# A change to a kernel

A Trainium2 kernel in raw Bass for eight cores. Each change is traced through the code before it is run; then its result is given, and at the end why.

## The inputs

From the reference program:

~~~python
D_MODEL = 1024
BATCH = 8
SEQ = 2048
DEPTH = 1
PLE_DIM = 256
D_FF = 2816
CONV_CH = 512
CONV_K = 3
SSM_WIDTH = 512
SSM_GROUP = 16
SSM_GROUPS = SSM_WIDTH // SSM_GROUP
SSM_STATE = 64
ALPHA = (2.0 * DEPTH) ** 0.25
BETA = (8.0 * DEPTH) ** -0.25
LN_EPS = 1e-5
IN_COLS = 3 * CONV_CH + SSM_WIDTH + 2 * D_MODEL
def setup_inputs(seed: int = 0) -> dict:
    key = jax.random.key(seed)
    ks = jax.random.split(key, 40)
    f32 = jnp.float32
    nrm = lambda k, shape, s: (jax.random.normal(k, shape, f32) * s)
    L = DEPTH
    def gain(k):
        return 1.0 + nrm(k, (L, D_MODEL), 0.01)
    def bias(k, n=D_MODEL):
        return nrm(k, (L, n), 0.01)
    n_idx = jnp.arange(SSM_STATE, dtype=f32)
    lam_re = -0.5 + nrm(ks[20], (L, SSM_GROUPS, SSM_STATE), 0.01)
    lam_im = math.pi * n_idx[None, None, :] + nrm(ks[21], (L, SSM_GROUPS, SSM_STATE), 0.01)
    log_step = jax.random.uniform(ks[22], (L, SSM_GROUPS), f32,
                                  math.log(0.001), math.log(0.1))
    return {
        "x": jax.random.normal(ks[0], (BATCH, SEQ, D_MODEL), f32),
        "p": jax.random.normal(ks[1], (DEPTH, BATCH, SEQ, PLE_DIM), f32),
        "ffn1_w_in": nrm(ks[2], (L, D_MODEL, 2 * D_FF), D_MODEL ** -0.5),
        "ffn1_w_out": nrm(ks[3], (L, D_FF, D_MODEL), BETA * D_FF ** -0.5),
        "ln1_g": gain(ks[4]),
        "ln1_b": bias(ks[5]),
        "mix_w_in": nrm(ks[6], (L, D_MODEL, IN_COLS), D_MODEL ** -0.5),
        "conv_w": nrm(ks[7], (L, CONV_K, CONV_CH), CONV_K ** -0.5),
        "conv_b": bias(ks[8], CONV_CH),
        "conv_w_out": nrm(ks[9], (L, CONV_CH, D_MODEL), BETA * CONV_CH ** -0.5),
        "ssm_lam_re": lam_re,
        "ssm_lam_im": lam_im,
        "ssm_log_step": log_step,
        "ssm_b_re": nrm(ks[23], (L, SSM_GROUPS, SSM_STATE, SSM_GROUP), (2.0 * SSM_GROUP) ** -0.5),
        "ssm_b_im": nrm(ks[24], (L, SSM_GROUPS, SSM_STATE, SSM_GROUP), (2.0 * SSM_GROUP) ** -0.5),
        "ssm_c_re": nrm(ks[25], (L, SSM_GROUPS, SSM_GROUP, SSM_STATE), (2.0 * SSM_STATE) ** -0.5),
        "ssm_c_im": nrm(ks[26], (L, SSM_GROUPS, SSM_GROUP, SSM_STATE), (2.0 * SSM_STATE) ** -0.5),
        "ssm_d": nrm(ks[27], (L, SSM_GROUPS, SSM_GROUP), 1.0),
        "ssm_w_glu": nrm(ks[28], (L, SSM_WIDTH, 2 * D_MODEL), BETA * SSM_WIDTH ** -0.5),
        "mix_w_out": nrm(ks[29], (L, D_MODEL, D_MODEL), BETA * D_MODEL ** -0.5),
        "ln2_g": gain(ks[10]),
        "ln2_b": bias(ks[11]),
        "ffn2_w_in": nrm(ks[12], (L, D_MODEL, 2 * D_FF), D_MODEL ** -0.5),
        "ffn2_w_out": nrm(ks[13], (L, D_FF, D_MODEL), BETA * D_FF ** -0.5),
        "ln3_g": gain(ks[14]),
        "ln3_b": bias(ks[15]),
        "ple_w_in": nrm(ks[16], (L, PLE_DIM, D_MODEL), BETA * PLE_DIM ** -0.5),
        "ple_w_gate": nrm(ks[17], (L, D_MODEL, D_MODEL), D_MODEL ** -0.5),
        "ln4_g": gain(ks[18]),
        "ln4_b": bias(ks[19]),
    }
~~~

## The kernel

This version passes the check below. Parts that the changes do not touch are left out, as marked.

~~~python
import math
from contextlib import ExitStack
import numpy as np
import concourse.bass as bass
import concourse.mybir as mybir
from concourse.bass_utils import run_bass_kernel_spmd
F32 = mybir.dt.float32
BF16 = mybir.dt.bfloat16
U8 = mybir.dt.uint8
AF = mybir.ActivationFunctionType
ALU = mybir.AluOpType
D = 1024
SEQ = 2048
DFF = 2816
NF = DFF // 128
NJ = NF // 2
PLE = 256
ALPHA = 2.0 ** 0.25
EPS = 1e-5
NCORES = 8
PT_AFTER = (32, 33, 34, 35)
CAST_AFTER = (33, 34, 35)
TP_AFTER = (37, 39, 41, 42)
PRE = 4
ROT_BEHIND = (1, 4, 6, 7)
CAST_BEHIND = {0: 3, 1: 4, 2: 5, 4: 6, 5: 7}
MERGE = [(ft, th) for ft in (2, 3, 0, 1, 4, 5, 6, 7) for th in range(2)]
MERGE_N = {u: i for i, u in enumerate(MERGE)}
WCH = [(0, 6), (6, 12), (12, 17), (17, 22)]
KB = 1024
def chunk_of(k):
    return [i for i, (a, b) in enumerate(WCH) if a <= k < b][0]
def mixer_order():
    def cc(ct):
        return [("cc", ct, th) for th in range(2)]
    def cb(ct):
        return [("cb", ct, th) for th in range(2)]
    def gx(ft):
        return [("gx", ft, th) for th in range(2)]
    def gc(ft):
        return [("gc", ft, th) for th in range(2)]
    def su(a, b):
        return [("su", s) for s in range(a, b)]
    def half(th):
        return [("cc", 0, th), ("cc", 1, th)]
# ... lines 46 to 50 left out
    for ft, th in MERGE:
        out += [("gs", ft, th), ("ga", ft, th)]
    return out
CCN = {k[1:]: i for i, k in enumerate([k for k in mixer_order() if k[0] == "cc"])}
def units(m, st):
    n = 4 + st
    return [(f, th) for th in range(2) for f in range(n)] + [(f, th) for f in range(n, NF) for th in range(2)]
UNITS = {(m, st): units(m, st) for m in range(2) for st in range(2)}
UN = {(m, st) + u: i for m, st in UNITS for i, u in enumerate(UNITS[m, st])}
def psum_order():
    out = []
    def unit(m, st, i):
        out.append(("f", m, st) + UNITS[m, st][i])
        if m == 0 and st == 0 and i in PT_AFTER:
            out.append(("pt", PT_AFTER.index(i)))
        if m == 0 and st == 0 and i in TP_AFTER:
            out.append(("tp", TP_AFTER.index(i)))
# ... lines 68 to 95 left out
PSN = {k: i for i, k in enumerate(psum_order())}
ONE_BANK = ("su", "cb", "ut", "st", "gx", "ga", "t")
def banks_of_uses():
    out, last, seen, b = {}, {}, [0] * 8, 0
    for k in psum_order():
        n = 1 if k[0] in ONE_BANK or k[0] == "gc" and k[2] < PRE else 2
        if b + n > 8:
            b = 0
        out[k] = (b, seen[b], [p for p in {last[i]: 0 for i in range(b, b + n) if i in last}])
        seen[b] += 1
        last.update((i, k) for i in range(b, b + n))
        b = (b + n) % 8
    return out
BANKS = banks_of_uses()
def weight_order():
    out = []
    for m in range(2):
        a, b, c = ((0, 1, 2), (1, 0, 2))[m]
        if m == 0:
            out += [(("f", 0, 0, j), j % 3) for j in range(NJ)]
        else:
            out += [(("f", 1, 0, j), (0, 3, 2, 1)[j] if j < 4 else (0, 2, 1)[(j - 4) % 3]) for j in range(NJ)]
        out += [(("cc", m, 0), c), (("su", m), a), (("cb", m), b), (("cc", m, 1), c)]
        out += [(("gc", m, 0), a), (("gc", m, 1), c), (("gc", m, 2), b), (("gc", m, 3), a)]
# ... lines 120 to 123 left out
WSLOT = dict(weight_order())
WKEYS = [k for k, _ in weight_order()]
WN = {k: [j for j in WKEYS if WSLOT[j] == WSLOT[k]].index(k) for k in WKEYS}
FWN = {k: [j for j in WKEYS if WSLOT[j] == WSLOT[k] and j[0] == "f"].index(k) for k in WKEYS if k[0] == "f"}
# ... lines 128 to 134 left out
    if key[0] == "cb":
        return ("cb", key[1], 3, 1)
    if key[0] == "gc":
        return ("gc", key[1], 2 * key[2] + 1, 1)
    if key[0] == "gs":
        return ("ga", key[1], 2 * key[2] + 1, 1)
    return ("pg", key[1], 7)
LN_SEQ = [{"o": (k[1], 2 * k[-2]), "mo": (k[1], 1), "pe": (k[1], 3)}[k[0]] + (k[-1],)
          for k in psum_order() if k[0] in ("o", "mo", "pe")]
LN_N = {k: i for i, k in enumerate(LN_SEQ)}
def tile_no(m, ln, s):
    return LN_N[m, ln, s]
def build_program():
    nc = bass.Bass("TRN2", target_bir_lowering=False)
    es = ExitStack()
    def din(name, shape):
        return nc.dram_tensor(name, list(shape), F32, kind="ExternalInput").ap()
    x_d = din("x", (SEQ, D))
    xt_d = din("x_t", (2, 2, 128, 4096))
    pt_d = din("p_t", (2, 128, 2048))
    wi_d = [din("ffn%d_w_in" % i, (NJ, 128, 4096)) for i in (1, 2)]
    wo_d = [din("ffn%d_w_out" % i, (128, NF, D)) for i in (1, 2)]
    lng_d = [din("ln%d_g" % i, (1, D)) for i in range(1, 5)]
    lnb_d = [din("ln%d_b" % i, (1, D)) for i in range(1, 5)]
    mcc_d = din("mix_w_cc_ch", (2, 128, 4096))
# ... lines 160 to 170 left out
    cs_d = nc.dram_tensor("phasors", [128, 2, 16, 128], F32).ap()
    out_d = nc.dram_tensor("out", [SEQ, D], F32, kind="ExternalOutput").ap()
    OFF = {}
    cur = 0
    for name, nbytes in (("X", 32 * KB), ("XT", 16 * KB), ("GB", 8 * KB), ("R1", 44 * KB), ("R2", 44 * KB),
                         ("R3", 24 * KB), ("S5C", 24 * KB), ("MISC", 16000)):
        OFF[name] = cur
        cur += nbytes
    arena = es.enter_context(nc.sbuf_tensor("arena", [128, cur], U8))
    def view(off, dtype, shape):
        n = 1
        for s in shape:
            n *= s
        a = arena[:, off:off + n * (4 if dtype == F32 else 2)].bitcast(dtype)
        if len(shape) == 1:
            return a
        names = " ".join("d%d" % i for i in range(len(shape)))
        kw = {"d%d" % i: shape[i] for i in range(len(shape) - 1)}
        return a.rearrange("p (%s) -> p %s" % (names, names), **kw)
    mo = OFF["MISC"]
    def misc(shape, dtype=F32):
        nonlocal mo
        n = 1
        for s in shape:
            n *= s
        v = view(mo, dtype, shape)
        mo = (mo + n * (4 if dtype == F32 else 2) + 63) // 64 * 64
        return v
    R1o, R2o = OFF["R1"], OFF["R2"]
    X = view(OFF["X"], F32, [8, 1024])
    XT = view(OFF["XT"], BF16, [8, 1024])
    GB = view(OFF["GB"], F32, [2, 1024])
    H = view(R1o, BF16, [NF, 1024])
    WOUT = view(R2o, BF16, [NF, 1024])
    WS = [view(OFF["R3"] + 8 * KB * i, BF16, [4096]) for i in range(3)] + [view(R2o + 36 * KB, BF16, [4096])]
    WS8 = [w.rearrange("p (k c) -> p k c", k=8) for w in WS]
    TOEP = view(OFF["S5C"], BF16, [32, 128])
    PT = view(OFF["S5C"] + 8 * KB, BF16, [32, 2, 64])
    QB = view(OFF["S5C"] + 16 * KB, BF16, [16, 2, 128])
    CSP = view(OFF["S5C"], F32, [2, 16, 129])
    IDF = misc([128])
    IDB = misc([128], BF16)
    XBo = mo
    MASK4 = misc([512])
    PWR = misc([2, 16, 8])
    mo = max(mo, XBo + 4 * KB)
    XB = [view(XBo + 2 * KB * i, BF16, [1024]) for i in range(2)]
    CW = misc([4, 4])
    VH = misc([2, 4, 2])
    SC = misc([16, 2])
    RHO = misc([16])
    P128 = misc([2, 16])
    CT = misc([2, 16, 2])
    DSK = misc([32])
    LNS = [misc([6]) for _ in range(2)]
    HALFPI = misc([1])
    ZZ1o = mo
    SM = misc([22, 16])
    PW = misc([2, 16, 9])
    mo = ZZ1o + 4160
    TO = mo
    TMPA = [misc([512]) for _ in range(2)]
# ... lines 233 to 235 left out
    MHALF = misc([1])
    ZEROS = misc([128], BF16)
    assert mo <= OFF["MISC"] + 16000
    GBs = view(OFF["GB"], F32, [6, 16, 16])
    PN = view(OFF["X"], F32, [16, 2, 128])
    QN = view(OFF["X"] + 16 * KB, F32, [16, 2, 128])
    PNB = view(OFF["X"] + 16 * KB, BF16, [16, 2, 128])
    TMASK = view(OFF["X"] + 24 * KB, F32, [2, 4, 128])
    TA = view(R2o, F32, [16, 128])
    (LR, LI, LS, DT, AA, TH, MAG, ZR, ZI, T1, T2, T3, T4,
     AR, DEN, WR, WI, ER, NI, IR, II) = [SM[:, i, :] for i in range(21)]
    CS = view(R1o, F32, [2, 16, 128])
    SU4 = view(R1o + 16 * KB, BF16, [32, 8, 16])
    UT = view(R1o + 24 * KB, BF16, [32, 128])
    V = view(R1o + 32 * KB, F32, [16, 2, 128])
    TR = [view(R1o + 48 * KB + 4 * KB * i, F32, [4, 2, 128]) for i in range(2)]
    SBF = view(R1o + 56 * KB, BF16, [16, 2, 128])
    CBZ = view(R1o + 64 * KB, BF16, [4, 1024])
    VV = [view(R1o + 72 * KB + 5 * KB * i, F32, [10, 128]) for i in range(2)]
    ZZ = [view(R1o + 82 * KB, F32, [8, 128]), view(ZZ1o, F32, [8, 128])]
    M1 = [view(o, F32, [1024]) for o in [R1o + 16 * KB, R1o + 20 * KB, OFF["GB"], OFF["GB"] + 4 * KB] +
          [R1o + 72 * KB + 4 * KB * i for i in range(4)]]
    WMO = view(R1o, BF16, [8, 1024])
    MT = [view(R1o + 24 * KB + 4 * KB * i, F32, [2, 512]) for i in range(2)]
    MG = view(R1o + 32 * KB, BF16, [8, 1024])
    STM = view(R1o + 48 * KB, BF16, [8, 512])
    ST_ = view(R1o + 56 * KB, BF16, [4, 1024])
    HF = view(R1o, F32, [NF, 512])
    WPI, PTT = [H[:, 6:22, 128 * i:128 * i + 128].rearrange("p (k a) c -> p k a c", k=2) for i in range(2)]
    GB4 = [HF[:, 6:22, 64 * i:64 * i + 64] for i in (2, 3)]
    EEp = [view(ZZ1o, F32, [16, 64]), HF[:, 6:22, 256:320]]
    T0 = view(TO, F32, [1024])
    JUNK = view(ZZ1o, BF16, [1024])
    T_LN = [[T0, T0], [view(R1o + o * KB, F32, [1024]) for o in (16, 20)], [T0, T0]]
    PSALL = es.enter_context(nc.psum_tensor("psall", [128, 4096], F32))
    def bank(key, h=0):
        b = BANKS[key][0] + h
        return PSALL[:, 512 * b:512 * b + 512]
    def pair(key):
        b = BANKS[key][0]
        return PSALL[:, 512 * b:512 * b + 1024]
    def sem(name):
        return es.enter_context(nc.semaphore(name))
    s_full = sem("psum_full")
    s_free = [sem("psum_free%d" % i) for i in range(8)]
    s_x = [sem("x_loaded%d" % i) for i in range(8)]
    s_out = [sem("out_stored%d" % i) for i in range(8)]
    s_gb = sem("gb_loaded")
    s_gb4 = sem("gb4_loaded")
    s_p = sem("p_loaded")
    s_wpi = sem("ple_w_in_loaded")
    s_xt = [sem("xt_loaded%d" % i) for i in range(2)]
    s_xt_k = sem("xt_second_half_loaded")
    s_last = sem("last_half_tile_done")
    s_ws = [sem("weights%d" % i) for i in range(4)]
    s_wb = [sem("second_weights%d" % i) for i in range(4)]
    s_wo = [sem("wout%d" % i) for i in range(4)]
    s_wmo = sem("wmo")
    s_par = sem("lam_loaded")
    s_bc = sem("bc_loaded")
    s_cs = [sem("phasors_stored"), sem("phasors_loaded")]
    s_pw = sem("scratch_free")
    s_const = sem("constants")
    s_idf = sem("masks")
    s_v = sem("dve_steps")
    s_a = sem("act_steps")
    s_sq = sem("square_done")
    s_var = sem("variance_done")
    s_z4 = sem("ple_sum_done")
    s_rstd = sem("rstd_done")
    s_vs = sem("mixer_variance_scaled")
    s_y = sem("ln_done")
    s_xb = sem("xb_cast")
    s_ptan = sem("pro_act")
    s_ptdv = sem("pro_dve")
    s_tm = sem("mixer_tmp")
    s_sbf = sem("sbf_done")
    s_silu = sem("silu_done")
    s_sig = sem("sigmoid_done")
    s_conv = sem("conv_done")
    s_z0 = sem("conv_first_term")
    def full(eng, key):
        eng.wait_ge(s_full, PSN[key] + 1)
    def free(ins, key):
        ins.then_inc(s_free[BANKS[key][0]], 1)
    def wait_freed(eng, key):
        eng.wait_ge(s_free[BANKS[key][0]], BANKS[key][1] + 1)
    x_v = x_d.rearrange("(m c s) d -> m c s d", m=2, s=8)
    o_v = out_d.rearrange("(m c s) d -> m c s d", m=2, s=8)
    def sp_program(sp):
# ... lines 326 to 332 left out
        for m in range(2):
            for ln in range(3):
# ... lines 335 to 341 left out
                elif ln == 2:
                    sp.wait_ge(s_y, tile_no(m, 1, 7) + 1)
                elif m == 1:
                    sp.wait_ge(s_y, tile_no(0, 2, 7) + 1)
                else:
                    sp.wait_ge(s_ptdv, 2)
# ... lines 348 to 364 left out
            for s in range(8):
                a = 0
                if m == 1 and s == 7:
                    a = 512
                    sp.wait_ge(s_last, 1)
                    sp.dma_start(out=o_v[m, :, s, 0:a], in_=X[:, s, 0:a]).then_inc(s_out[s], 16)
                sp.wait_ge(s_y, tile_no(m, 3, s) + 1)
                sp.dma_start(out=o_v[m, :, s, a:1024], in_=X[:, s, a:1024]).then_inc(s_out[s], 16)
        for s in range(8):
            sp.wait_ge(s_out[s], 32 if s < 7 else 48)
    def pool_program(pool):
        def load_f(m, st, j, halves=(0, 1)):
            key = ("f", m, st, j)
            i, n = WSLOT[key], WN[key]
            if n > 0:
                full(pool, last_use_of_weights([k for k in WKEYS if WSLOT[k] == i][n - 1]))
            for h in halves:
                pool.dma_start(out=WS[i][:, 2048 * h:2048 * h + 2048],
                               in_=wi_d[st][j][:, 2048 * h:2048 * h + 2048]).then_inc((s_ws, s_wb)[h][i], 16)
        def load(key, src):
            i, n = WSLOT[key], WN[key]
            if n > 0:
                full(pool, last_use_of_weights([k for k in WKEYS if WSLOT[k] == i][n - 1]))
            n = 3072 if key[0] == "gc" else 4096
            pool.dma_start(out=WS[i][:, 0:n], in_=src).then_inc(s_ws[i], 16)
        def load_wout(st, ci):
            a, b = WCH[ci]
            pool.dma_start(out=WOUT[:, a:b, :], in_=wo_d[st][:, a:b, :]).then_inc(s_wo[ci], 16)
        def load_xt(m, th, a=0, b=512):
            pool.dma_start(out=XT[:, :, th * 512 + a:th * 512 + b],
                           in_=xt_d[m, th].rearrange("p (k c) -> p k c", k=8)[:, :, a:b]).then_inc(s_xt[th], 16)
        def rstd(m, ln, s):
            n = tile_no(m, ln, s)
            st = LNS[n % 2]
            pool.wait_ge(s_var, n + 1)
            if ln == 1:
                pool.tensor_scalar(st[:, 3:4], st[:, 3:4], 1.0 / 1024, 16 * EPS, ALU.mult, ALU.add).then_inc(s_vs, 1)
                pool.wait_ge(s_vs, 8 * m + s + 1)
            pool.tensor_tensor(st[:, 5:6], st[:, 3:4], MHALF, ALU.pow).then_inc(s_rstd, 1)
        load_f(0, 0, 0, (0,))
        for h, s_half in enumerate((s_xt[0], s_xt_k)):
            pool.dma_start(out=XT[:, 4 * h:4 * h + 4, 0:512],
                           in_=xt_d[0, 0].rearrange("p (k c) -> p k c", k=8)[:, 4 * h:4 * h + 4, :]).then_inc(s_half, 16)
        load_f(0, 0, 0, (1,))
        load_f(0, 0, 1)
        load_xt(0, 1)
        load_f(0, 0, 2)
        pool.wait_ge(s_const, 1)
        pool.affine_select(out=IDF, in_=IDF, pattern=[[-1, 128]], compare_op=ALU.is_equal, fill=0.0,
                           base=0, channel_multiplier=1).then_inc(s_idf, 1)
        mk = MASK4.rearrange("p (a b c) -> p a b c", a=4, b=8)
        pool.affine_select(out=mk, in_=mk, pattern=[[0, 4], [16, 8], [0, 16]], compare_op=ALU.is_ge,
                           fill=0.0, base=15, channel_multiplier=-1).then_inc(s_idf, 1)
        for m in range(2):
            for st in range(2):
                for j in range(NJ):
                    ahead = 4 if m == 1 and st == 0 else 3
                    if j + ahead < NJ:
                        load_f(m, st, j + ahead)
                    if j % 2 == 0 and j < 8:
                        if j == 0 and st == 0 and m == 1:
                            full(pool, ("o", 0, 1, 7))
                        if j == 6 and st == 0 and m == 1:
                            full(pool, last_use_of_weights(("f", 1, 0, 1)))
                        if j == 0 and st == 1:
                            full(pool, ("mo", m, 7))
                        ci = j // 2 if m + st > 0 else (1, 2, 3, 0)[j // 2]
                        if m + st == 0 and ci == 0:
                            pool.wait_ge(s_ptdv, 2)
                        load_wout(st, ci)
                if st == 0:
# ... lines 436 to 444 left out
                    load(("gs", m, 0), mgs_d[0])
                    pool.wait_ge(s_sbf, 4 * m + 4)
                    pool.dma_start(out=WMO, in_=mwo_d).then_inc(s_wmo, 16)
                    load(("gs", m, 2), mgs_d[2])
                    load(("gs", m, 3), mgs_d[3])
# ... lines 450 to 457 left out
            for _, ln, s in [k for k in LN_SEQ if k[0] == m and k[1] >= 2]:
                if ln == 2 and s == 0:
                    full(pool, ("o", m, 1, 0))
                    pool.dma_start(out=WPI, in_=pwi_d.rearrange("p (k a c) -> p k a c", k=2, a=8)).then_inc(s_wpi, 16)
                if ln == 2 and s == 1:
                    full(pool, ("o", m, 1, 1))
                    pool.dma_start(out=PTT, in_=pt_d[m].rearrange("p (k a c) -> p k a c", k=2, a=8)).then_inc(s_p, 16)
                if m == 0 and ln == 2 and s == 7:
                    full(pool, ("o", 0, 1, 7))
# ... lines 467 to 479 left out
    def pe_program(pe):
        order = iter(psum_order())
        def take(key):
            assert next(order) == key, key
            for p in BANKS[key][2]:
                wait_freed(pe, p)
        def weights(key):
            i = WSLOT[key]
            pe.wait_ge(s_ws[i], 16 * (WN[key] + 1))
            return i
        def transposes(m, ln, s):
            key = ("t", m, ln, s)
            pe.wait_ge(s_xb, 24 * m + 8 * (ln - 1) + s + 1)
            take(key)
            psb = bank(key).bitcast(BF16)
            for k in range(8):
                ins = pe.transpose(psb[:, k * 128:(k + 1) * 128], XB[s % 2][:, k * 128:(k + 1) * 128], IDB)
            ins.then_inc(s_full, 1)
        def ffn_unit(m, st, f, th):
            key = ("f", m, st, f, th)
            wkey = ("f", m, st, f // 2)
            w = WS[weights(wkey)][:, 2048 * (f % 2):2048 * (f % 2) + 2048].rearrange("p (k c) -> p k c", k=8)
            if f % 2 == 1:
                pe.wait_ge(s_wb[WSLOT[wkey]], 16 * (FWN[wkey] + 1))
            if f == 0 and st == 0:
                pe.wait_ge(s_xt[th], 16 * (m + 1) + 16 * m * th)
            if f == 0 and st == 1:
                for i in range(4):
                    wait_freed(pe, ("t", m, 2, 4 * th + i))
            take(key)
            for h in range(2):
                for k in range(8):
                    if (m, st, f, th, h, k) == (0, 0, 0, 0, 0, 4):
                        pe.wait_ge(s_xt_k, 16)
                    ins = pe.matmul(bank(key, h), lhsT=w[:, k, 128 * h:128 * h + 128], rhs=XT[:, k, th * 512:(th + 1) * 512],
                                    start=k == 0, stop=k == 7)
            ins.then_inc(s_full, 1)
        def ffn_out(m, st, s):
            key = ("o", m, st, s)
            take(key)
            for h in range(2):
                for k in range(NF):
                    if s % 4 == 0 and h == 0:
                        wait_freed(pe, ("f", m, st, k, s // 4))
                    if s == 0 and h == 0 and k in (0, 6, 12, 17):
                        pe.wait_ge(s_wo[chunk_of(k)], 16 * (2 * m + st + 1))
                    ins = pe.matmul(bank(key, h), lhsT=H[:, k, s * 128:(s + 1) * 128],
                                    rhs=WOUT[:, k, h * 512:(h + 1) * 512], start=k == 0, stop=k == NF - 1)
            ins.then_inc(s_full, 1)
        def tables_pt(q):
            if q == 0:
                pe.wait_ge(s_ptdv, 1)
                pe.wait_ge(s_idf, 2)
                pe.wait_ge(s_const, 2)
            take(("pt", q))
            for i in range(8):
                gp, ri = 4 * q + i // 2, i % 2
                ins = pe.transpose(pair(("pt", q))[:, i * 128:(i + 1) * 128], PN[:, gp, ri, :], IDF)
            ins.then_inc(s_full, 1)
        def tables_tp(q):
            if q == 0:
                pe.wait_ge(s_ptan, 5)
            take(("tp", q))
            for par in range(2):
                sl = slice(par * 64, (par + 1) * 64)
                for gpl in range(4):
                    gp = 4 * q + gpl
                    for ri in range(2):
                        ins = pe.matmul(bank(("tp", q), par)[:, gpl * 128:(gpl + 1) * 128], lhsT=PNB[sl, gp, ri, :],
                                        rhs=QB[sl, gp, ri, :], start=ri == 0, stop=ri == 1)
            ins.then_inc(s_full, 1)
# ... lines 551 to 673 left out
        def mix_out(m, s):
            key = ("mo", m, s)
            if s == 0:
                pe.wait_ge(s_wmo, 16 * (m + 1))
            if s % 4 == 0:
                pe.wait_ge(s_tm, 16 * m + 15 + s // 4)
            take(key)
            for h in range(2):
                for k in range(8):
                    ins = pe.matmul(bank(key, h), lhsT=MG[:, k, s * 128:(s + 1) * 128],
                                    rhs=WMO[:, k, h * 512:(h + 1) * 512], start=k == 0, stop=k == 7)
            ins.then_inc(s_full, 1)
        def gate(m, s):
            key = ("pg", m, s)
            sl = [weights(("pg", m, 0)), weights(("pg", m, 1))]
            wait_freed(pe, ("t", m, 3, s))
            take(key)
            for hf in range(2):
                for k in range(8):
                    ins = pe.matmul(bank(key, hf), lhsT=XT[:, k, s * 128:(s + 1) * 128],
                                    rhs=WS8[sl[hf]][:, k, :], start=k == 0, stop=k == 7)
            ins.then_inc(s_full, 1)
        def embed(m, s):
            key = ("pe", m, s)
            if s == 0:
                pe.wait_ge(s_p, 16 * (m + 1))
                pe.wait_ge(s_wpi, 16 * (m + 1))
            take(key)
            for hf in range(2):
                for kt in range(2):
                    ins = pe.matmul(bank(key, hf).rearrange("p (a c) -> p a c", a=4), lhsT=PTT[:, kt, s, :],
                                    rhs=WPI[:, kt, 4 * hf:4 * hf + 4, :], start=kt == 0, stop=kt == 1)
            ins.then_inc(s_full, 1)
        for key in psum_order():
# ... lines 708 to 722 left out
            elif kind == "pe":
                embed(*key[1:])
            else:
                mixer_use(key[1], (kind,) + key[2:])
    def act_program(act):
        def evac_t(m, ln, s):
            key = ("t", m, ln, s)
            full(act, key)
            free(act.activation(out=XT[:, :, s * 128:(s + 1) * 128],
                                in_=bank(key).bitcast(BF16).rearrange("p (a b) -> p a b", a=8), func=AF.Copy), key)
        def square(m, l, s, src_key):
            n = tile_no(m, l, s)
            if src_key is None:
                act.wait_ge(s_z4, 8 * m + s + 1)
            else:
                wait_freed(act, src_key)
            if s >= 2 and l in (0, 2):
                full(act, ("t", m, l + 1, s - 2))
            x, unused = X[:, s, :], JUNK if l == 1 else XB[s % 2]
            if l == 3:
                x, unused = x.rearrange("p (a b) -> p a b", a=16), EEp[s % 2]
            act.activation(out=unused, in_=x, func=AF.Square, accum_out=LNS[n % 2][:, 4:5]).then_inc(s_sq, 1)
        def cast(m, l, s):
            n = tile_no(m, l, s)
            act.wait_ge(s_y, n + 1)
            act.activation(out=XB[s % 2], in_=X[:, s, :], func=AF.Copy).then_inc(s_xb, 1)
        def tables_pt(q):
            key = ("pt", q)
            full(act, key)
            if q == 0:
                act.wait_ge(s_cs[0], 16)
            for i in range(4):
                gp = 4 * q + i
                ins = act.activation(out=PT[:, 2 * gp:2 * gp + 2, :, :],
                                     in_=pair(key)[:, i * 256:(i + 1) * 256].rearrange(
                                         "p (ri par n) -> p par ri n", ri=2, par=2), func=AF.Copy)
            free(ins, key)
        def tables_cast(i):
            if i < 2:
                act.wait_ge(s_ptdv, 2)
                act.activation(out=QB[:, 8 * i:8 * i + 8], in_=QN[:, 8 * i:8 * i + 8], func=AF.Copy).then_inc(s_ptan, 1)
            else:
                act.wait_ge(s_ptan, 4)
                for h in range(2):
                    ins = act.activation(out=PNB[:, 8 * h:8 * h + 8], in_=PN[:, 8 * h:8 * h + 8], func=AF.Copy)
                ins.then_inc(s_ptan, 1)
        def ffn_unit(m, st, f, th):
            u = UN[m, st, f, th]
            if m == 0 and st == 0 and u == 1:
                act.wait_ge(s_par, 16)
                act.activation(out=DT, in_=LS, func=AF.Exp).then_inc(s_ptan, 1)
            if m == 0 and st == 0 and u == 2:
                act.wait_ge(s_v, 2)
                act.activation(out=MAG, in_=AA, func=AF.Exp)
                act.activation(out=RHO, in_=AA, func=AF.Exp, scale=8.0)
                act.activation(out=ER, in_=AA, func=AF.Exp, scale=-8.0)
                act.activation(out=ZI, in_=TH, func=AF.Sin, scale=1.0 / 32)
                act.activation(out=ZR, in_=TH, func=AF.Sin, scale=1.0 / 32, bias=HALFPI).then_inc(s_ptan, 1)
            key = ("f", m, st, f, th)
            full(act, key)
            if u >= 2:
                wait_freed(act, ("f", m, st) + UNITS[m, st][u - 2])
            act.activation(out=TMPA[u % 2], in_=bank(key, 0), func=AF.Silu).then_inc(s_silu, 1)
            if m == 0 and st == 0 and u in CAST_AFTER:
                tables_cast(CAST_AFTER.index(u))
        def mixer_use(m, key):
# ... lines 789 to 795 left out
            elif kind == "cc":
                ct, th = key[1:]
                full(act, full_key)
                if ct >= 1:
                    wait_freed(act, ("cc", m, ct - 1, th))
                act.activation(out=TMPA[th], in_=b1, func=AF.Copy).then_inc(s_silu, 1)
                if th == 1:
                    wait_freed(act, ("cc", m, ct, 0))
# ... lines 804 to 812 left out
                    if m == 0:
                        act.activation(out=VH[:, 1, ct, :], in_=v[:, 8:10, 127], func=AF.Copy).then_inc(s_a, 1)
                        act.wait_ge(s_a, ct + 1)
                    act.activation(out=ZZ[ct % 2], in_=v[:, 2:10, :], func=AF.Identity,
                                   bias=CW[:, ct, 3:4], scale=CW[:, ct, 2:3]).then_inc(s_z0, 1)
            elif kind == "ut":
                q = key[1]
# ... lines 820 to 829 left out
            elif kind == "gc" and key[1] >= PRE:
                ft, th = key[1:]
                full(act, full_key)
                wait_freed(act, ("cc", m, 3, th) if ft == PRE else ("gc", m, ft - 1, th))
                act.activation(out=TMPA[th], in_=b0, func=AF.Tanh, scale=0.5).then_inc(s_sig, 1)
            elif kind == "y":
                q = key[1]
# ... lines 837 to 857 left out
        def gate(m, s):
            key = ("pg", m, s)
            full(act, key)
            if s >= 2:
                act.wait_ge(s_z4, 8 * m + s - 1)
                act.wait_ge(s_sq, tile_no(m, 3, s - 2) + 1)
            free(act.activation(out=EEp[s % 2], in_=pair(key).rearrange("p (a b) -> p a b", a=16), func=AF.Sigmoid), key)
        act.wait_ge(s_const, 2)
        for key in psum_order():
# ... lines 867 to 876 left out
            elif kind == "t":
                m, ln, s = key[1:]
                evac_t(m, ln, s)
                if ln == 2:
                    if s < 4:
                        square(m, 1, s + 3, ("mo", m, s + 3))
                    if s < 6:
                        cast(m, 1, s + 2)
                elif s < (2 if ln == 3 else 7):
                    cast(m, ln - 1, s + 1)
                elif ln == 3 and s == 7:
                    square(m, 3, 5, None)
                    gate(m, 6)
            elif kind == "mo":
                m, s = key[1:]
                if s < 3 or s == 7:
                    square(m, 1, s, key)
                if s in (1, 2):
                    cast(m, 1, s - 1)
            elif kind == "pg":
                m, s = key[1:]
                if s != 6:
                    gate(m, s)
                if s in CAST_BEHIND:
                    cast(m, 2, CAST_BEHIND[s])
            elif kind == "pe" and key[2] != 5:
                square(key[1], 3, key[2], None)
            elif kind != "tp":
                mixer_use(key[1], (kind,) + key[2:])
    def dve_program(dve):
        nv = 0
        def chain(ins):
            nonlocal nv
            ins.then_inc(s_v, 1)
            nv += 1
            dve.wait_ge(s_v, nv)
        def tt(o, a, b, op):
            chain(dve.tensor_tensor(o, a, b, op))
        def ts(o, a, s1, s2, op0, op1=None):
            if s2 is None:
                chain(dve.tensor_scalar(o, a, s1, None, op0))
            else:
                chain(dve.tensor_scalar(o, a, s1, s2, op0, op1))
        def cp(o, a):
            chain(dve.tensor_copy(o, a))
        def ln_sum(m, l, s, src, src_key, scal, eps, before=None):
            n = tile_no(m, l, s)
            st = LNS[n % 2]
            x = X[:, s, :]
            if l == 3:
                x = x.rearrange("p (a b) -> p a b", a=16)
            gain, t = (GB[:, 0, :], T_LN[l][s % 2]) if l < 3 else (GB4[0], x)
            if l == 0:
                dve.wait_ge(s_x[s], 16 * (m + 1))
            if src_key is not None:
                full(dve, src_key)
            ins = dve.scalar_tensor_tensor(out=x, in0=x, scalar=scal, in1=src, op0=ALU.mult,
                                           op1=ALU.add, accum_out=st[:, 0:1])
            if src_key is None:
                ins.then_inc(s_z4, 1)
                dve.wait_ge(s_z4, 8 * m + s + 1)
            else:
                free(ins, src_key)
                wait_freed(dve, src_key)
            ts(st[:, 1:2], st[:, 0:1], -1.0 / 1024, None, ALU.mult)
            if l != 1:
                chain(dve.scalar_tensor_tensor(out=st[:, 2:3], in0=st[:, 1:2], scalar=st[:, 1:2], in1=eps, op0=ALU.mult,
                                               op1=ALU.subtract))
            def variance():
                dve.wait_ge(s_sq, n + 1)
                if l == 1:
                    dve.scalar_tensor_tensor(out=st[:, 3:4], in0=st[:, 1:2], scalar=st[:, 0:1], in1=st[:, 4:5],
                                             op0=ALU.mult, op1=ALU.add).then_inc(s_var, 1)
                    return
                dve.scalar_tensor_tensor(out=st[:, 3:4], in0=st[:, 4:5], scalar=1.0 / 1024, in1=st[:, 2:3],
                                         op0=ALU.mult, op1=ALU.subtract).then_inc(s_var, 1)
            if before is not None:
                ln_out(*before)
            if l in (1, 3):
                variance()
            if s == 0 and l < 3:
                dve.wait_ge(s_gb, 32 * (3 * m + l + 1))
            elif s == 0:
                dve.wait_ge(s_gb4, 32 * (m + 1))
            chain(dve.scalar_tensor_tensor(out=t, in0=x, scalar=st[:, 1:2], in1=gain, op0=ALU.add, op1=ALU.mult))
            if l in (0, 2):
                variance()
        def ln_out(m, l, s):
            n = tile_no(m, l, s)
            dve.wait_ge(s_rstd, n + 1)
            x = X[:, s, :]
            if l == 3:
                x = x.rearrange("p (a b) -> p a b", a=16)
            bias, t = (GB[:, 1, :], T_LN[l][s % 2]) if l < 3 else (GB4[1], x)
            if (m, l, s) == (1, 3, 7):
                dve.scalar_tensor_tensor(out=x[:, 0:8], in0=t[:, 0:8], scalar=LNS[n % 2][:, 5:6], in1=bias[:, 0:8],
                                         op0=ALU.mult, op1=ALU.add).then_inc(s_last, 1)
                x, t, bias = x[:, 8:16], t[:, 8:16], bias[:, 8:16]
            dve.scalar_tensor_tensor(out=x, in0=t, scalar=LNS[n % 2][:, 5:6], in1=bias,
                                     op0=ALU.mult, op1=ALU.add).then_inc(s_y, 1)
        def prologue():
            dve.wait_ge(s_ptan, 1)
# ... lines 979 to 982 left out
            def square(n):
                for _ in range(n):
                    tt(T1, ZR, ZR, ALU.mult)
                    tt(T2, ZI, ZI, ALU.mult)
                    tt(T3, ZR, ZI, ALU.mult)
                    tt(ZR, T1, T2, ALU.subtract)
                    ts(ZI, T3, 2.0, None, ALU.mult)
            def unit_length():
                tt(T1, ZR, ZR, ALU.mult)
                tt(T2, ZI, ZI, ALU.mult)
                tt(T1, T1, T2, ALU.add)
                ts(T1, T1, -0.5, 1.5, ALU.mult, ALU.add)
                tt(ZR, ZR, T1, ALU.mult)
                tt(ZI, ZI, T1, ALU.mult)
            def cmul(orr, oi, ar, ai, br, bi, t1, t2):
                tt(orr, ar, br, ALU.mult)
                tt(t1, ai, bi, ALU.mult)
                tt(orr, orr, t1, ALU.subtract)
                tt(oi, ar, bi, ALU.mult)
                tt(t2, ai, br, ALU.mult)
                tt(oi, oi, t2, ALU.add)
            def doubling(tab, n, t):
                br = tab[:, 0, :, n:n + 1].broadcast_to([128, 16, n])
                bi = tab[:, 1, :, n:n + 1].broadcast_to([128, 16, n])
                cmul(tab[:, 0, :, n + 1:2 * n + 1], tab[:, 1, :, n + 1:2 * n + 1],
                     tab[:, 0, :, 1:n + 1], tab[:, 1, :, 1:n + 1], br, bi, t, t)
# ... lines 1009 to 1065 left out
            def wide(x):
                return x.unsqueeze(2).broadcast_to([128, 16, 16])
# ... lines 1068 to 1071 left out
            def v4(ap):
                return ap.rearrange("p g (s j) -> p g s j", s=8)
            def pw_b(pw, ri):
                return pw[:, ri, :, :].unsqueeze(3).broadcast_to([128, 16, 8, 16])
            def bc_b(x):
                return x.unsqueeze(2).broadcast_to([128, 16, 8, 16])
# ... lines 1078 to 1080 left out
            PWQ = PW[:, :, :, 1:9]
# ... lines 1082 to 1090 left out
            yield
            dve.tensor_tensor(PNi, PNi, TA4, ALU.add).then_inc(s_ptdv, 1)
            dve.wait_ge(s_ptdv, 1)
            yield
# ... lines 1095 to 1108 left out
        def tables_tp(q):
            key = ("tp", q)
            full(dve, key)
            msk = MASK4.rearrange("p (a b) -> p a b", a=4).unsqueeze(1).broadcast_to([128, 2, 4, 128])
            tt(TMASK, pair(key).rearrange("p (a b c) -> p a b c", a=2, b=4), msk, ALU.mult)
            for gpl in range(4):
                for par in range(2):
                    g = 2 * (4 * q + gpl) + par
                    ins = dve.scalar_tensor_tensor(out=TOEP[:, g, :], in0=IDF, scalar=DSK[:, g:g + 1],
                                                   in1=TMASK[:, par, gpl, :], op0=ALU.mult, op1=ALU.add)
            free(ins, key)
            wait_freed(dve, key)
        steps = prologue()
        def ffn_unit(m, st, f, th):
            u = UN[m, st, f, th]
            key = ("f", m, st, f, th)
            full(dve, key)
            dve.wait_ge(s_silu, (2 * m + st) * 44 + 8 * (m + st) + u + 1)
            free(dve.tensor_tensor(H[:, f, th * 512:(th + 1) * 512], TMPA[u % 2], bank(key, 1), ALU.mult), key)
            if m == 0 and st == 0:
                next(steps, None)
                if u == PT_AFTER[0]:
                    assert next(steps, "end") == "end"
# ... lines 1132 to 1150 left out
        def rotate_out(m, q):
            g4 = slice(4 * q, 4 * q + 4)
            cr = CS[:, 0, g4, 1:128].unsqueeze(2).broadcast_to([128, 4, 2, 127])
            ci = CS[:, 1, g4, 1:128].unsqueeze(2).broadcast_to([128, 4, 2, 127])
            v = V[:, g4, :, 0:127]
            t0, t1 = [t[:, :, :, 0:127] for t in (TR if q < 3 else (V[:, 0:4], V[:, 4:8]))]
            tt(t0, v, cr, ALU.mult)
            tt(t1, v, ci, ALU.mult)
            cp(SBF[:, g4, :, 0], SC[:, g4, :])
            tt(SBF[:, g4, 0, 1:128], t0[:, :, 0, :], t1[:, :, 1, :], ALU.subtract)
            dve.tensor_tensor(SBF[:, g4, 1, 1:128], t0[:, :, 1, :], t1[:, :, 0, :], ALU.add).then_inc(s_sbf, 1)
            dve.wait_ge(s_sbf, 4 * m + q + 1)
        def carry(m):
            last = V[:, :, :, 127]
            tt(CT[:, 0], last, P128[:, 0, :].unsqueeze(2).broadcast_to([128, 16, 2]), ALU.mult)
            tt(CT[:, 1], last, P128[:, 1, :].unsqueeze(2).broadcast_to([128, 16, 2]), ALU.mult)
            tt(SC[:, :, 0], CT[:, 0, :, 0], CT[:, 1, :, 1], ALU.subtract)
            tt(SC[:, :, 1], CT[:, 0, :, 1], CT[:, 1, :, 0], ALU.add)
        def conv(m, ct):
            v, z = VV[ct % 2], ZZ[ct % 2]
            for th in range(2):
                wait_freed(dve, ("cc", m, ct, th))
            dve.wait_ge(s_z0, 4 * m + ct + 1)
            for r, k in ((1, 1), (0, 0)):
                chain(dve.scalar_tensor_tensor(out=z, in0=v[:, r:r + 8, :], scalar=CW[:, ct, k:k + 1], in1=z,
                                               op0=ALU.mult, op1=ALU.add))
        def mixer_use(m, key):
            kind, full_key = key[0], (key[0], m) + key[1:]
            b0 = bank(full_key, 0)
            b1 = bank(full_key, 1) if kind not in ONE_BANK and not (kind == "gc" and key[1] < PRE) else b0
            if kind == "cc":
                ct, th = key[1:]
                full(dve, full_key)
                dve.wait_ge(s_silu, (2 * m + 1) * 44 + 8 * m + CCN[ct, th] + 1)
                free(dve.tensor_tensor(VV[ct % 2][:, 2 + 4 * th:6 + 4 * th, :], b0.rearrange("p (a b) -> p a b", a=4),
                                       TMPA[th].rearrange("p (a b) -> p a b", a=4), ALU.mult), full_key)
            elif kind == "e":
                rotate_in(m, key[1])
            elif kind == "cb":
                ct, th = key[1:]
                if ct == 0 and th == 0:
                    conv(m, 0)
                full(dve, full_key)
                free(dve.tensor_tensor(CBZ[:, ct, th * 512:(th + 1) * 512], b0,
                                       ZZ[ct % 2][:, 4 * th:4 * th + 4, :].rearrange("p a b -> p (a b)"), ALU.mult), full_key)
                if th == 1 and ct < 3:
                    conv(m, ct + 1)
            elif kind == "gc":
                ft, th = key[1:]
                full(dve, full_key)
                o = M1[ft][:, th * 512:(th + 1) * 512]
                if ft < PRE:
                    wait_freed(dve, ("gx", m, ft, th))
                    a = o
                else:
                    dve.wait_ge(s_sig, 8 * m + 2 * (ft - PRE) + th + 1)
                    a = TMPA[th]
                free(dve.scalar_tensor_tensor(out=o, in0=a, scalar=1.0, in1=b1, op0=ALU.add, op1=ALU.mult), full_key)
                if th == 1 and ft in ROT_BEHIND:
                    rotate_out(m, ROT_BEHIND.index(ft))
                if th == 1 and ft == 3 and m == 0:
                    carry(m)
            elif kind == "st" and key[1] % 2 == 1:
                full(dve, full_key)
                if key[1] == 1:
                    full(dve, ("y", m, 3))
                free(dve.tensor_copy(ST_[:, key[1], :], b0.bitcast(BF16)), full_key)
            elif kind == "ga":
                ft, th = key[1:]
                t2, t3 = MT[MERGE_N[ft, th] % 2][:, 0, :], MT[MERGE_N[ft, th] % 2][:, 1, :]
                wait_freed(dve, ("gs", m, ft, th))
                full(dve, full_key)
                free(dve.scalar_tensor_tensor(out=t3, in0=t3, scalar=1.0, in1=b0, op0=ALU.add, op1=ALU.mult), full_key)
                wait_freed(dve, full_key)
                chain(dve.scalar_tensor_tensor(out=t2, in0=t2, scalar=1.0, in1=t3, op0=ALU.add, op1=ALU.mult))
                m1 = M1[ft][:, th * 512:(th + 1) * 512]
                wait_freed(dve, ("gc", m, ft, th))
                dve.scalar_tensor_tensor(out=MG[:, ft, th * 512:(th + 1) * 512], in0=m1, scalar=2.0, in1=t2,
                                         op0=ALU.mult, op1=ALU.add).then_inc(s_tm, 1)
        def embed(m, s, before):
            key = ("pe", m, s)
            full(dve, key)
            wait_freed(dve, ("pg", m, s))
            free(dve.tensor_tensor(EEp[s % 2], pair(key).rearrange("p (a b) -> p a b", a=16), EEp[s % 2], ALU.mult), key)
            wait_freed(dve, key)
            ln_sum(m, 3, s, EEp[s % 2], None, ALPHA, EPS1, before)
# ... lines 1237 to 1249 left out
        for key in psum_order():
# ... lines 1251 to 1281 left out
_NC_CACHE = {}
def kernel(**inputs):
# ... lines 1284 to 1288 left out
    def rows(a):
        return a.reshape(-1, 128, a.shape[1]).transpose(1, 0, 2)
    def flat(a, lead):
        return np.ascontiguousarray(a).reshape(a.shape[:lead] + (-1,))
    def by_state(a):
        return a.reshape((16, 2, 64) + a.shape[2:]).transpose((1, 2, 0) + tuple(range(3, a.ndim + 1))).reshape(
            (128, 16) + a.shape[2:])
# ... lines 1296 to 1307 left out
    def per_ft(parts, q):
        return np.concatenate([flat(a[:, :, c0 + 128 * ft:c0 + 128 * ft + 128], 1) for ft in (2 * q, 2 * q + 1)
                               for a, c0 in parts], axis=1)
# ... lines 1311 to 1319 left out
    shared["ssm_d"] = np.ascontiguousarray(np.tile(f["ssm_d"].T, (8, 1)))
# ... lines 1321 to 1334 left out
~~~

## The check

Each version is built for the chip and then run in the instruction-level simulator with its race detector on. The run must end, and the outputs must be finite and agree with the reference within bounds. A version can fail by a data race, a semaphore race, a deadlock, NaN or inf, wrong values, a read of memory that it has not written, or a refusal by the build. The simulator fills memory that was never written with NaN and refuses most reads of bytes that still belong to an earlier tile.

## Change 1, to the kernel above

~~~diff
--- before.py
+++ after.py
@@ -144,6 +144,7 @@
 LN_N = {k: i for i, k in enumerate(LN_SEQ)}
 def tile_no(m, ln, s):
     return LN_N[m, ln, s]
+SHARED_ENDS = [(1, 3, 5), (1, 3, 6)]
 def build_program():
     nc = bass.Bass("TRN2", target_bir_lowering=False)
     es = ExitStack()
@@ -303,6 +304,8 @@
     s_var = sem("variance_done")
     s_z4 = sem("ple_sum_done")
     s_rstd = sem("rstd_done")
+    s_t = sem("product_for_shared_end")
+    s_tr = sem("shared_end_scaled")
     s_vs = sem("mixer_variance_scaled")
     s_y = sem("ln_done")
     s_xb = sem("xb_cast")
@@ -401,13 +404,19 @@
                 pool.tensor_scalar(st[:, 3:4], st[:, 3:4], 1.0 / 1024, 16 * EPS, ALU.mult, ALU.add).then_inc(s_vs, 1)
                 pool.wait_ge(s_vs, 8 * m + s + 1)
             pool.tensor_tensor(st[:, 5:6], st[:, 3:4], MHALF, ALU.pow).then_inc(s_rstd, 1)
+            if (m, ln, s) in SHARED_ENDS:
+                pool.wait_ge(s_tr, SHARED_ENDS.index((m, ln, s)) + 1)
+                x = X[:, s, :].rearrange("p (a b) -> p a b", a=16)
+                pool.tensor_tensor(x, x, GB4[1], ALU.add).then_inc(s_y, 1)
         load_f(0, 0, 0, (0,))
         for h, s_half in enumerate((s_xt[0], s_xt_k)):
             pool.dma_start(out=XT[:, 4 * h:4 * h + 4, 0:512],
                            in_=xt_d[0, 0].rearrange("p (k c) -> p k c", k=8)[:, 4 * h:4 * h + 4, :]).then_inc(s_half, 16)
         load_f(0, 0, 0, (1,))
         load_f(0, 0, 1)
-        load_xt(0, 1)
+        for h, s_half in enumerate((s_xt[1], s_xt_k)):
+            pool.dma_start(out=XT[:, 4 * h:4 * h + 4, 512:1024],
+                           in_=xt_d[0, 1].rearrange("p (k c) -> p k c", k=8)[:, 4 * h:4 * h + 4, :]).then_inc(s_half, 16)
         load_f(0, 0, 2)
         pool.wait_ge(s_const, 1)
         pool.affine_select(out=IDF, in_=IDF, pattern=[[-1, 128]], compare_op=ALU.is_equal, fill=0.0,
@@ -507,12 +516,14 @@
                 for i in range(4):
                     wait_freed(pe, ("t", m, 2, 4 * th + i))
             take(key)
-            for h in range(2):
-                for k in range(8):
-                    if (m, st, f, th, h, k) == (0, 0, 0, 0, 0, 4):
-                        pe.wait_ge(s_xt_k, 16)
-                    ins = pe.matmul(bank(key, h), lhsT=w[:, k, 128 * h:128 * h + 128], rhs=XT[:, k, th * 512:(th + 1) * 512],
-                                    start=k == 0, stop=k == 7)
+            hk = [(h, k) for h in range(2) for k in range(8)]
+            if (m, st, f) == (0, 0, 0):
+                hk.sort(key=lambda i: i[1] // 4)
+            for h, k in hk:
+                if (m, st, f, h, k) == (0, 0, 0, 0, 4):
+                    pe.wait_ge(s_xt_k, 16 * th + 16)
+                ins = pe.matmul(bank(key, h), lhsT=w[:, k, 128 * h:128 * h + 128], rhs=XT[:, k, th * 512:(th + 1) * 512],
+                                start=k == 0, stop=k == 7)
             ins.then_inc(s_full, 1)
         def ffn_out(m, st, s):
             key = ("o", m, st, s)
@@ -742,6 +753,11 @@
             if l == 3:
                 x, unused = x.rearrange("p (a b) -> p a b", a=16), EEp[s % 2]
             act.activation(out=unused, in_=x, func=AF.Square, accum_out=LNS[n % 2][:, 4:5]).then_inc(s_sq, 1)
+        def end_scaled(m, l, s):
+            n = tile_no(m, l, s)
+            act.wait_ge(s_t, SHARED_ENDS.index((m, l, s)) + 1)
+            act.wait_ge(s_rstd, n + 1)
+            act.activation(out=X[:, s, :], in_=X[:, s, :], func=AF.Identity, scale=LNS[n % 2][:, 5:6]).then_inc(s_tr, 1)
         def cast(m, l, s):
             n = tile_no(m, l, s)
             act.wait_ge(s_y, n + 1)
@@ -899,7 +915,11 @@
                     gate(m, s)
                 if s in CAST_BEHIND:
                     cast(m, 2, CAST_BEHIND[s])
+                if (m, s) == (1, 7):
+                    end_scaled(1, 3, 6)
             elif kind == "pe" and key[2] != 5:
+                if key[1:] == (1, 6):
+                    end_scaled(1, 3, 5)
                 square(key[1], 3, key[2], None)
             elif kind != "tp":
                 mixer_use(key[1], (kind,) + key[2:])
@@ -958,10 +978,16 @@
                 dve.wait_ge(s_gb, 32 * (3 * m + l + 1))
             elif s == 0:
                 dve.wait_ge(s_gb4, 32 * (m + 1))
-            chain(dve.scalar_tensor_tensor(out=t, in0=x, scalar=st[:, 1:2], in1=gain, op0=ALU.add, op1=ALU.mult))
+            ins = dve.scalar_tensor_tensor(out=t, in0=x, scalar=st[:, 1:2], in1=gain, op0=ALU.add, op1=ALU.mult)
+            if (m, l, s) in SHARED_ENDS:
+                ins.then_inc(s_t, 1)
+            else:
+                chain(ins)
             if l in (0, 2):
                 variance()
         def ln_out(m, l, s):
+            if (m, l, s) in SHARED_ENDS:
+                return
             n = tile_no(m, l, s)
             dve.wait_ge(s_rstd, n + 1)
             x = X[:, s, :]
~~~

### Trace

1. The hunks, in order.
 - `SHARED_ENDS = [(1, 3, 5), (1, 3, 6)]`: two LN tiles of the last half.
 - New semaphores `s_t`, `s_tr`.
 - Pool `rstd`: after the power, waits `s_tr`, adds `GB4[1]` to `X[:, s, :]`, increments `s_y`.
 - Pool prologue: `load_xt(0, 1)` becomes two DMAs, k 0-3 on `s_xt[1]`, k 4-7 on `s_xt_k`.
 - PE `ffn_unit`: matmul order sorted by k half for (0,0,0), with a wait on `s_xt_k` at `16 * th + 16`.
 - ACT `end_scaled`: scales X by rstd in place, increments `s_tr`; called after gate (1,7) and before square (1,3,6).
 - DVE `ln_sum`: increments `s_t` instead of chaining; `ln_out` returns early for shared tiles.

2. XT loads. `s_xt[1]` receives 16 from the first DMA of th 1, so the PE wait for th=1, `16 * (m + 1) + 16 * m * th` = 16 for m=0, is met by k 0-3 alone. For m=1, th=1 it is 48: that implies two further increments of 16 in m=1 loads, partly unseen; the count from m=0 stays 16, as before. So no constant shifts.

3. `s_xt_k`: DMA A (th 0, k 4-7) adds 16, DMA B (th 1, k 4-7) adds 16. PE waits 16 at th=0 and 32 at th=1. Question: can the wait for 16 be met by a mix of A and B? Both are issued from the Pool queue with no wait between A and B: A, then `load_f(0,0,0,(1,))`, `load_f(0,0,1)`, the first half of th 1, then B. There is no Pool wait in that stretch: `load_f` waits only when `n > 0`, and keys j=0,1 have WN 0 in slots 0 and 1. Hence A and B can both be in flight while PE waits for 16. The Trainium skill's DMA page says that two DMAs in flight sharing one semaphore let early engine completions of the later fill the count of the earlier, and that each in-flight buffer needs its own semaphore. On 16 engines, B's +1 from a fast engine can stand in for A's missing +1 from a slow one. Is this closed by each engine consuming its ring in order? The page says the increment is a strongly ordered write per engine, and the count is across engines, so a fast engine could supply two while a slow one supplied none. The wait of 16 is thus meetable by different increments.

4. Test whether any consumer orders B after the PE wait. The PE wait at th=0 is the first unit's (0,0,0,0,4) and nothing on Pool precedes B that depends on PE. The same pattern on existing semaphores: `s_xt[0]` receives one DMA before its wait; `s_wb[0]` gets one per `load_f` whose slot reuse follows `full(pool, ...)`; `s_ws` likewise. `s_wo[ci]`, one per ci and stage, is gated by `full`. `s_idf` and `s_ptan` are compute increments. So the base keeps one in-flight DMA per semaphore value; this change introduces the first exception. The printed `s_gb` waits of 32 cover pairs of DMAs together and are awaited at the full sum, which is safe; here 16 is a partial sum of two DMAs in flight.

5. PE order. For f=0, th=0: sort is stable on `k // 4`, giving (0,0..3),(1,0..3),(0,4..7),(1,4..7). The wait is at h=0,k=4, ahead of every k >= 4 matmul. Groups of h=0 and h=1 interleave, but `bank(key, h)` are two separate banks, each with its own start at k=0, so no zero region is shared. `w[:, k, 128h...]` for f=0 lies in the first 2048 columns, loaded by `s_ws[0]`. Sound. For th=1, 32 is the complete sum of both DMAs; this wait is exact.

6. Unit order: `units(0,0)` runs th=0 for f 0..3, then th=1 for f 0..3. f=1..3 at th=0 read k 4-7 after the first wait; th=1 f>=1 follow the f=0 wait. Coverage is complete apart from step 3's mixing.

7. Shared ends: data flow. For tile (1,3,5), DVE writes t = x in place (`t` is x for l=3) and increments `s_t` to 1. ACT waits `s_t` >= 1 and `s_rstd` >= n+1, scales X, `s_tr` 1; Pool waits `s_tr` >= 1, adds `GB4[1]`, `s_y` +1. The result (x - mean)·gain·rstd + bias agrees with `ln_out`. `st[:, 1:2]` was completed by `ts` chain, and ACT's square has completed before variance (`s_sq` wait precedes the product), so X is not overwritten under it. Bias operand `GB4[1]` is SBUF, covered for Pool since DVE waited `s_gb4` at s=0 and `s_t` follows transitively. Both Pool inputs are SBUF fp32.

8. `s_y` counts: tiles of one LN_SEQ order. Pool now increments for 5 and 6, DVE for 4 and 7. Question: can tile 7's DVE increment come before Pool's tile 6? SP waits `s_y >= tile_no(1,3,s)+1`. For s=5, n+1 could be met by DVE's increment only if DVE finishes tile 7 before Pool finishes 5 or 6. DVE `ln_out(1,3,7)` waits `s_rstd >= n+1` for tile 7; Pool issues rstd(7) after the add for 6, and both adds follow tile 5's. Pool issue order places the add ahead of the power, and Pool instruction completion is per core; yet the power reads different bytes, and semaphore increments of compute instructions on one engine's FIFO stand in order. The opposite edge, tile 4's DVE increment before Pool's tile 5: Pool's add for 5 needs `s_tr`, from `s_t`. `before` ln_out(4) is called in `ln_sum(5)` ahead of the product, so DVE's tile-4 end is issued earlier on the DVE queue than the `s_t` increment. Ordered.

9. Deadlock check: ACT `end_scaled(1,3,5)` comes before square 6, and needs DVE's tile 5 product and Pool rstd 5; both need `s_sq` of tile 5, issued at "t" s=7. DVE tile 6's variance needs square 6, later. `end_scaled` 6 follows gate 7, and product 6 needs square 6, ahead of it. LNS has two slots: tile 7's `ts` writes the slot of tile 5, columns 0-1, while ACT reads column 5, rewritten only by Pool after `s_tr`. No cycle seen; parts of the DVE loop are left out.

10. Weighing. The shared ends hold on the printed lines. The fault met first is at the opening of the run: `pe.wait_ge(s_xt_k, 16)` can be met by a mixture of two unordered DMAs, which a race detector would flag whatever the timing. The forecast is a semaphore race.

Verdict before the run: it fails with a semaphore race (chance of passing: 10 in 100).

### Result

The version failed with a semaphore race.

~~~text
SemaphoreRace: PE (I-555) waits for semaphore $131 xt_second_half_loaded >= 16, which can be met by Pool (I-152) (incremented it to 16) and also by Pool (I-157) (incremented it to 32): on hardware the wait may pass after either.
~~~

## Trying a fix

Step 3 found this fault. PE I-555 is the th=0 wait for $131 >= 16; Pool I-152 is the th=0 load of k 4-7, and Pool I-157 the unordered th=1 load that brings the total to 32. Each load needs its own semaphore, which keeps the split.

~~~diff
--- before.py
+++ after.py
@@ -288,4 +288,5 @@
     s_xt = [sem("xt_loaded%d" % i) for i in range(2)]
     s_xt_k = sem("xt_second_half_loaded")
+    s_xt_k1 = sem("xt_second_half_loaded1")
     s_last = sem("last_half_tile_done")
     s_ws = [sem("weights%d" % i) for i in range(4)]
@@ -415,5 +416,5 @@
         load_f(0, 0, 0, (1,))
         load_f(0, 0, 1)
-        for h, s_half in enumerate((s_xt[1], s_xt_k)):
+        for h, s_half in enumerate((s_xt[1], s_xt_k1)):
             pool.dma_start(out=XT[:, 4 * h:4 * h + 4, 512:1024],
                            in_=xt_d[0, 1].rearrange("p (k c) -> p k c", k=8)[:, 4 * h:4 * h + 4, :]).then_inc(s_half, 16)
@@ -522,5 +523,5 @@
             for h, k in hk:
                 if (m, st, f, h, k) == (0, 0, 0, 0, 4):
-                    pe.wait_ge(s_xt_k, 16 * th + 16)
+                    pe.wait_ge((s_xt_k, s_xt_k1)[th], 16)
                 ins = pe.matmul(bank(key, h), lhsT=w[:, k, 128 * h:128 * h + 128], rhs=XT[:, k, th * 512:(th + 1) * 512],
                                 start=k == 0, stop=k == 7)
~~~

Each second-half load now brings its own semaphore from 0 to 16, and the PE wait for its th takes that whole count, so no other DMA can fill it. One semaphore is added and no byte moves. The remaining risk is in the shared ends, which the first fault may have hidden: the order of gate 7 and square 6 rests on left-out lines, and s_y is now incremented by two engines. Their printed chains appear ordered. Chance of passing: 83 in 100.

The patched version passed the check.

The run confirms that each second-half load on its own semaphore satisfies the check, and that the shared ends pass with it; the patched version was not run on a chip. The patch cures the fault: each wait for 16 now takes the whole count of its one DMA. It gives up one more semaphore and no overlap, and both the split loads and the shared ends stay. The forecast's doubt about gate 7 and square 6 rested on left-out lines, as it says.

## Why change 1 failed

The rule comes from the message and from the DMA page of the Trainium skill: with two DMAs in flight on one semaphore, a threshold below their joint total can pass on the later one's early engine completions. Before the change the printed lines put one DMA only on `s_xt_k`, so 16 was its full total.

On a chip the values could be wrong, since PE could read `XT` k 4 to 7 before all partitions land; this is not run.

The trace in hindsight. The forecast was right for the right cause. Step 3 decided it.

Step 8 is false in "both adds follow tile 5's": the adds are those of tiles 5 and 6, and only tile 6's follows tile 5's. Its "Pool instruction completion is per core" is also false: by the GPSIMD page of the Trainium skill an instruction completes when all eight cores are done, and only the start of the next one is per core. The claim in step 8 that `ln_sum` of tile 5 receives tile 4's end as `before` rests on left-out calls of `embed`.

Step 4's "the base keeps one in-flight DMA per semaphore value" rested partly on left-out loads, and printed lines contradict it: at m=1 two stores on `s_out[7]` can be in flight together, safely, since the last wait is for the full 48.

Step 9 rested on left-out lines of the DVE loop, as it admits. It is inexact on the columns: `ts` writes column 1 only, while the sum before it writes column 0 and the lines after it write columns 2 and 3; column 5 is still left to Pool. The patched version keeps the shared ends unchanged and passes, which settles the doubts of steps 7 to 9 for the simulator only.

To carry over. When a load is split into DMAs that reuse a semaphore, check, for every wait below the total, that each increment it does not count is ordered after the wait or after the increments it counts. Where neither holds, add such an order, wait for the total, or give each piece its own semaphore; the last keeps the pieces in flight together and each wait on its own piece.
